# A change to a kernel

A Trainium2 kernel in Tile for eight cores. Each change is traced through the code before it is run; then its result is given, and at the end why.

## The inputs

From the reference program:

~~~python
D_MODEL = 1024
BATCH = 1
SEQ = 1024
DEPTH = 1
N_META = 16
BLOCK = 128
META_PAD = BLOCK - N_META
RET_HEADS = 4
RET_DK = D_MODEL // 8
RET_DV = D_MODEL // 4
DIFF_HEADS = 8
DIFF_HD = D_MODEL // 16
DIFF_VD = 2 * DIFF_HD
CONV_WIDTH = D_MODEL
CONV_K = 3
N_BRANCH = 3
BRANCH_W = D_MODEL
D_FF = 4 * D_MODEL
EPS = 1e-6
NEG_INF = -1e30
IN_WIDTHS = (RET_HEADS * RET_DK, RET_HEADS * RET_DK, RET_HEADS * RET_DV, RET_HEADS * RET_DV,
             2 * DIFF_HEADS * DIFF_HD, 2 * DIFF_HEADS * DIFF_HD, DIFF_HEADS * DIFF_VD,
             CONV_WIDTH, CONV_WIDTH, CONV_WIDTH, N_BRANCH * D_MODEL)
D_IN = sum(IN_WIDTHS)
kernel_name = "hybrid_retention_diffattn_shortconv_block"
_drawn_inputs = setup_float32
def setup_float32(seed: int = 0) -> dict:
    key = jax.random.key(0)
    ks = jax.random.split(key, 13)
    nrm = jax.random.normal
    f32 = jnp.float32
    return {
        "x": nrm(ks[0], (BATCH, SEQ, D_MODEL), f32),
        "meta_tokens": nrm(ks[1], (N_META, D_MODEL), f32),
        "norm1_w": 1.0 + 0.02 * nrm(ks[2], (DEPTH, D_MODEL), f32),
        "w_in": nrm(ks[3], (DEPTH, D_MODEL, D_IN), f32) * D_MODEL ** -0.5,
        "conv_w": nrm(ks[4], (DEPTH, CONV_K, CONV_WIDTH), f32) * CONV_K ** -0.5,
        "diff_lambda": 0.1 * nrm(ks[5], (DEPTH, 4, DIFF_HD), f32),
        "diff_subln_w": 1.0 + 0.02 * nrm(ks[6], (DEPTH, DIFF_VD), f32),
        "w_branch": nrm(ks[7], (DEPTH, N_BRANCH, BRANCH_W, D_MODEL), f32) * BRANCH_W ** -0.5,
        "w_out": nrm(ks[8], (DEPTH, D_MODEL, D_MODEL), f32) * D_MODEL ** -0.5,
        "norm2_w": 1.0 + 0.02 * nrm(ks[9], (DEPTH, D_MODEL), f32),
        "w_up": nrm(ks[10], (DEPTH, D_MODEL, D_FF), f32) * D_MODEL ** -0.5,
        "w_down": nrm(ks[11], (DEPTH, D_FF, D_MODEL), f32) * D_FF ** -0.5,
        "final_norm_w": 1.0 + 0.02 * nrm(ks[12], (D_MODEL,), f32),
    }
def setup_float32(seed=0):
    import zlib
    import numpy as np
    out = dict(_drawn_inputs(seed))
    spreads = {}
    factors = {'diff_subln_w': 7.148, 'norm2_w': 3.545, 'final_norm_w': 2.875}
    for name, (base, spread) in spreads.items():
        noise = np.random.default_rng([zlib.crc32(name.encode()), seed]).standard_normal(out[name].shape)
        drawn = base * np.exp(spread * noise) if base else spread * noise
        out[name] = __import__('jax').numpy.asarray(drawn.astype(out[name].dtype))
    for name, factor in factors.items():
        out[name] = (out[name] * factor).astype(out[name].dtype)
    return out
def setup_inputs():
    return {k: jnp.asarray(v).astype(jnp.bfloat16) for k, v in setup_float32(0).items()}
~~~

## The kernel

This version passes the check below.

~~~python
import numpy as np
import ml_dtypes
import concourse.bass as bass
import concourse.tile as tile
from concourse import mybir
BF = mybir.dt.bfloat16
F32 = mybir.dt.float32
ACT = mybir.ActivationFunctionType
ALU = mybir.AluOpType
AX = mybir.AxisListType
T = 1040
NM = 16
EPS = 1e-6
NB = 8
GRP = [list(range(8))]
def input_shard_spec():
    return {"conv_w": (None, None, ("core_a", "core_b", "hbm"))}
def _consts():
    bf = ml_dtypes.bfloat16
    sq = np.zeros((128, 256), np.float32)
    sq[:, 0:128] = np.eye(128)
    q = np.arange(128)
    sq[:, 128:256] = np.where(q[:, None] >= q[None, :], 0.0, -1e30)
    pos = np.arange(T, dtype=np.float64)
    kaug = np.zeros((8, 2, T), np.float64)
    for h in range(8):
        slope = 2.0 ** (-(h + 1))
        kaug[h, 0] = slope * 32 * (pos // 32)
        kaug[h, 1] = slope * (pos % 32)
    ret = np.zeros((8, 128, 260), np.float32)
    i = np.arange(128, dtype=np.float64)
    for c in range(8):
        h = c // 2
        lg = np.log1p(-np.exp2(-5.0 - h))
        d = i[None, :] - i[:, None]
        ret[c, :, 0:128] = np.where(d >= 0, np.exp(lg * np.maximum(d, 0)), 0.0)
        ret[c, :, 128:256] = np.exp(lg * (i + 1.0))[None, :]
        ret[c, :, 256] = np.exp(lg * (127.0 - i))
        ret[c, :, 257] = np.exp(lg * 128.0)
        ret[c, 0:16, 258] = np.exp(lg * (127.0 - np.arange(112, 128)))
    return sq.astype(bf), kaug.astype(bf), ret
def kernel(tc, ins, outs):
    nc = tc.nc
    out = outs[0]
    x = ins["x"]
    w_in = ins["w_in"]
    sq_np, kaug_np, ret_np = _consts()
    sq_d = nc.inline_tensor(sq_np, name="c_sq")
    kaug_d = nc.inline_tensor(kaug_np, name="c_kaug")
    ret_d = nc.inline_tensor(ret_np, name="c_ret")
    with tc.tile_pool(name="cst", bufs=1) as cst, \
         tc.tile_pool(name="xch", bufs=1) as xch, \
         tc.tile_pool(name="wst2", bufs=1) as wst2:
        sq = cst.tile([128, 256], BF, name="sq")
        ident = sq[:, 0:128]
        mbias = sq[:, 128:256]
        rows = cst.tile([32, 128], BF, name="rows")
        colw = cst.tile([128, 32], F32, name="colw")
        mhalf = cst.tile([128, 1], F32, name="mhalf")
        ones = cst.tile([128, 128], BF, name="ones")
        gin = xch.tile([128, 8, 3, 128], BF, name="gin")
        din = xch.tile([128, 8, 128], BF, name="din")
        cin = xch.tile([128, 8, 128], BF, name="cin")
        rin = xch.tile([128, 8, 2, 128], BF, name="rin")
        def big():
            return wst2.tile([128, 8, 1024], BF, name="big", tag="big", bufs=5)
        nc.gpsimd.memset(mhalf[:], -0.5)
        nc.gpsimd.memset(ones[:], 1.0 / 256)
        def rstd_of(pool, ms, p, tag):
            r = pool.tile([128, 1], F32, name=tag, tag=tag, bufs=4)
            nc.gpsimd.tensor_tensor(r[0:p], ms, mhalf[0:p, 0:1], ALU.pow)
            return r
        with tc.tile_pool(name="s1", bufs=1) as s1, \
             tc.tile_pool(name="ps", bufs=1, space=bass.MemoryType.PSUM) as ps, \
             tc.collective(replica_groups=GRP, shared_outs=[gin[:], din[:], cin[:], rin[:]], sems=4) as cc:
            sem_g, sem_d, sem_c, sem_r = cc.sems
            def proj_ps():
                return ps.tile([128, 512], F32, name="pj", tag="pj", bufs=2)
            def tr_ps(tag="trp"):
                return ps.tile([128, 1024], BF, name="trp", tag=tag, bufs=2)
            def xtile(name):
                return s1.tile([128, T], BF, name=name, tag="xt", bufs=9)
            nc.scalar.dma_start(out=sq[:], in_=sq_d[:, :])
            xt = [xtile("xt") for t in range(9)]
            for t in (1, 2, 0, 3, 4):
                src = ins["meta_tokens"][:, :] if t == 0 else x[0, (t - 1) * 128:t * 128, :]
                nc.sync.dma_start(out=xt[t][0:(NM if t == 0 else 128), 0:1024], in_=src)
            nc.scalar.dma_start(out=rows[0:8, :], in_=ins["norm1_w"][0, :].rearrange("(k p) -> k p", p=128))
            pid = nc.sync.partition_id()
            odd = pid % 2
            off = pid * 128
            hoff = (pid // 2) * 128
            wv = w_in[0].rearrange("(k p) n -> p k n", p=128)
            def wtile(cols, n=128, tag="w", bufs=5):
                w = s1.tile([128, 8, n], BF, name="w", tag=tag, bufs=bufs)
                for i, (o, b, sz) in enumerate(cols):
                    at = sum(c[2] for c in cols[:i])
                    nc.sync.dma_start(out=w[:, :, at:at + sz], in_=wv[:, :, bass.ds(o + b, sz)])
                return w
            w_dq = wtile([(off, 3072, 128)])
            w_dk = wtile([(off, 4096, 128)])
            kq = [s1.tile([128, T], BF, name=f"kq{m}") for m in range(2)]
            qq = [s1.tile([128, 1024], BF, name=f"qq{m}") for m in range(2)]
            w_v = wtile([(off, 1024, 128), (off, 5120, 128)], 256, "wv", 1)
            for t in range(5, 9):
                nc.sync.dma_start(out=xt[t][:, 0:1024], in_=x[0, (t - 1) * 128:t * 128, :])
            w_rq = wtile([(hoff, 0, 128)])
            w_rk = wtile([(hoff, 512, 128)])
            for m in range(2):
                nc.gpsimd.memset(qq[m][64:66, :], 1.0)
                nc.sync.dma_start(out=kq[m][64:66, :], in_=kaug_d[bass.ds(pid, 1), :, :].rearrange("a r t -> (a r) t"))
            lamt = s1.tile([128, 256], BF, name="lamt")
            nc.sync.dma_start(out=lamt[:], in_=ins["diff_lambda"][0].rearrange("a b -> (a b)").partition_broadcast(128))
            nc.sync.dma_start(out=rows[8:16, :], in_=ins["norm2_w"][0, :].rearrange("(k p) -> k p", p=128))
            nc.sync.dma_start(out=rows[16:19, :], in_=ins["conv_w"][0, :, :])
            nc.sync.dma_start(out=rows[19:20, :], in_=ins["diff_subln_w"][:, :])
            rc = s1.tile([128, 260], F32, name="rc")
            nc.sync.dma_start(out=rc[:], in_=ret_d[bass.ds(pid, 1), :, :].rearrange("a p n -> (a p) n"))
            w_rg = wtile([(off, 2048, 128)])
            w_g = wtile([(pid * 384, 9216, 384)], 384, "wg", 1)
            w_cc = wtile([(off, 7168, 128)])
            w_cx = wtile([(off, 8192, 128)])
            w_cb = wtile([(off, 6144, 128)])
            wbr = {}
            for b in (1, 0, 2):
                wbr[b] = big()
                nc.sync.dma_start(out=wbr[b][:], in_=ins["w_branch"][0, b].rearrange("(k p) n -> p k n", p=128))
            wout = big()
            nc.sync.dma_start(out=wout[:], in_=ins["w_out"][0].rearrange("(k p) n -> p k n", p=128))
            wupv = ins["w_up"][0].rearrange("(k p) n -> p k n", p=128)
            wdnv = ins["w_down"][0].rearrange("(k p) n -> p k n", p=128)
            wup = [big()]
            nc.sync.dma_start(out=wup[0][:], in_=wupv[:, :, 0:1024])
            cps = tr_ps()
            nc.tensor.transpose(cps[:, 0:8], rows[0:8, :], ident[0:8, 0:8])
            nc.vector.tensor_copy(colw[:, 0:8], cps[:, 0:8])
            n1 = [colw[:, k:k + 1] for k in range(8)]
            cw = [colw[:, 16 + k:17 + k] for k in range(3)]
            sub_w = colw[:, 19:20]
            hT = s1.tile([128, 8, T], BF, name="hT")
            def norm_tile(t):
                p = NM if t == 0 else 128
                junk = s1.tile([128, T], BF, name="junk", tag="P", bufs=4)
                ss = s1.tile([128, 1], F32, name="ss", tag="ss", bufs=4)
                if t % 2 == 1:
                    nc.scalar.activation(junk[0:p, 0:1024], xt[t][0:p, 0:1024], ACT.Square, accum_out=ss[0:p])
                else:
                    nc.vector.scalar_tensor_tensor(junk[0:p, 0:1024], xt[t][0:p, 0:1024], 1.0, xt[t][0:p, 0:1024],
                                                   op0=ALU.mult, op1=ALU.mult, accum_out=ss[0:p])
                nc.vector.tensor_scalar(ss[0:p], ss[0:p], 1.0 / 1024, EPS, op0=ALU.mult, op1=ALU.add)
                rs = rstd_of(s1, ss[0:p], p, "rs")
                nc.vector.tensor_scalar_mul(xt[t][0:p, 0:1024], xt[t][0:p, 0:1024], rs[0:p])
            TR_TAGS = ["trp", "sp", "ov"]
            ntr = [0]
            def trans_tiles(ts, c0):
                n = sum(NM if t == 0 else 128 for t in ts)
                per = 1024 // max(n, 128)
                for k0 in range(0, 8, per):
                    pt = tr_ps(TR_TAGS[ntr[0] % 3])
                    ntr[0] += 1
                    for k in range(k0, k0 + per):
                        for i, t in enumerate(ts):
                            p = NM if t == 0 else 128
                            o = (k - k0) * (1024 // per) + i * 128
                            nc.tensor.transpose(pt[:, o:o + p], xt[t][0:p, k * 128:(k + 1) * 128], ident[0:p, 0:p])
                    for k in range(k0, k0 + per):
                        o = (k - k0) * (1024 // per)
                        if k % 2 == 0:
                            nc.vector.tensor_scalar_mul(hT[:, k, c0:c0 + n], pt[:, o:o + n], n1[k])
                        else:
                            nc.scalar.activation(hT[:, k, c0:c0 + n], pt[:, o:o + n], ACT.Copy, scale=n1[k])
            for t in (1, 2, 0, 3, 4):
                norm_tile(t)
            trans_tiles([1, 2, 3, 4], NM)
            trans_tiles([0], 0)
            for t in range(5, 9):
                norm_tile(t)
            trans_tiles([5, 6, 7, 8], NM + 512)
            META, H0, H1 = (0, NM), (NM, 512), (NM + 512, 512)
            def projT(w, chunks, evac, wo=0):
                for (c0, n) in chunks:
                    pt = proj_ps()
                    for k in range(8):
                        nc.tensor.matmul(pt[:, 0:n], lhsT=w[:, k, wo:wo + 128], rhs=hT[:, k, c0:c0 + n],
                                         start=(k == 0), stop=(k == 7))
                    evac(pt, c0, n)
            def ev_dq(pt, c0, n):
                nc.scalar.mul(qq[0][0:64, c0 - NM:c0 - NM + n], pt[0:64, 0:n], 0.125)
                nc.vector.tensor_scalar_mul(qq[1][0:64, c0 - NM:c0 - NM + n], pt[64:128, 0:n], 0.125)
            def ev_dk(pt, c0, n):
                nc.vector.tensor_copy(kq[0][0:64, c0:c0 + n], pt[0:64, 0:n])
                nc.scalar.copy(kq[1][0:64, c0:c0 + n], pt[64:128, 0:n])
            V = s1.tile([128, 9, 256], BF, name="V")
            def projV(t):
                p = NM if t == 0 else 128
                c0 = 0 if t == 0 else NM + (t - 1) * 128
                pt = proj_ps()
                for k in range(8):
                    nc.tensor.matmul(pt[0:p, 0:256], lhsT=hT[:, k, c0:c0 + p], rhs=w_v[:, k, :], start=(k == 0), stop=(k == 7))
                nc.any.tensor_copy(V[0:p, t, :], pt[0:p, 0:256])
            qT = qdT = kT = kd = None
            qT, qdT, kT, kd = xtile("qT"), xtile("qdT"), xtile("kT"), xtile("kd")
            intraT = rc[:, 0:128]
            qdec = rc[:, 128:256]
            def ev_rq(pt, c0, n):
                a = c0 - NM
                nc.scalar.copy(qT[:, a:a + n], pt[:, 0:n])
                nc.vector.tensor_mul(qdT[:, a:a + n].rearrange("p (c i) -> p c i", i=128),
                                     pt[:, 0:n].rearrange("p (c i) -> p c i", i=128),
                                     qdec.unsqueeze(1).to_broadcast([128, n // 128, 128]))
            def ev_rk(pt, c0, n):
                nc.scalar.mul(kT[:, c0:c0 + n], pt[:, 0:n], 128.0 ** -0.5)
            projT(w_dq, [H0], ev_dq)
            projT(w_dk, [META, H0], ev_dk)
            for t in range(5):
                projV(t)
            projT(w_dq, [H1], ev_dq)
            projT(w_dk, [H1], ev_dk)
            for t in range(5, 9):
                projV(t)
            cps = tr_ps()
            nc.tensor.transpose(cps[:, 0:20], rows[0:20, :], ident[0:20, 0:20])
            nc.vector.tensor_copy(colw[:, 8:20], cps[:, 8:20])
            lamp = s1.tile([128, 2, 64], F32, name="lamp")
            lams = s1.tile([128, 4], F32, name="lams")
            lt = lamt[:].rearrange("p (a b c) -> p a b c", a=2, b=2)
            nc.vector.tensor_mul(lamp[:], lt[:, :, 0, :], lt[:, :, 1, :])
            nc.vector.reduce_sum(lams[:, 0:2], lamp[:], axis=AX.X)
            nc.scalar.activation(lams[:, 0:2], lams[:, 0:2], ACT.Exp)
            nc.vector.tensor_sub(lams[:, 2:3], lams[:, 1:2], lams[:, 0:1])
            nc.vector.tensor_scalar_add(lams[:, 2:3], lams[:, 2:3], -0.2)
            nlam = lams[:, 2:3]
            dsend = s1.tile([128, 8, 128], BF, name="dsend", tag="xt", bufs=9)
            bnds = [0, 400, 912, 1040]
            def attn_block(b):
                n = NM + 128 * (b + 1)
                P = []
                s1t = []
                for m in range(2):
                    S = s1.tile([128, T], F32, name="S", tag="S", bufs=2)
                    mx = s1.tile([128, 4], F32, name="mx", tag="mx", bufs=4)
                    nch = 0
                    for ci in range(3):
                        lo, hi = bnds[ci], min(bnds[ci + 1], n)
                        if lo >= n:
                            break
                        nch += 1
                        sp = ps.tile([128, 512], F32, name="sp", tag="sp", bufs=2)
                        last = hi == n
                        nc.tensor.matmul(sp[:, 0:hi - lo], lhsT=qq[m][0:66, b * 128:(b + 1) * 128], rhs=kq[m][0:66, lo:hi],
                                         start=True, stop=not last)
                        if last:
                            nc.tensor.matmul(sp[:, n - 128 - lo:n - lo], lhsT=ident, rhs=mbias, start=False, stop=True)
                        nc.vector.tensor_scalar(S[:, lo:hi], sp[:, 0:hi - lo], 1.0, -3.0e38, op0=ALU.mult, op1=ALU.max,
                                                accum_out=mx[:, ci:ci + 1])
                    nmx = s1.tile([128, 1], F32, name="nmx", tag="nmx", bufs=4)
                    nc.vector.tensor_reduce(nmx[:], mx[:, 0:nch], axis=AX.X, op=ALU.max, negate=True)
                    Pm = s1.tile([128, T], BF, name="P", tag="P", bufs=4)
                    sm = s1.tile([128, 1], F32, name="sm", tag="sm", bufs=6)
                    nc.scalar.activation(Pm[:, 0:n], S[:, 0:n], ACT.Exp, bias=nmx[:], accum_out=sm[:])
                    P.append(Pm)
                    s1t.append(sm)
                cf = s1.tile([128, 4], F32, name="cf", tag="cf", bufs=3)
                nc.vector.reciprocal(cf[:, 0:1], s1t[1][:])
                nc.vector.scalar_tensor_tensor(cf[:, 1:2], s1t[0][:], nlam, cf[:, 0:1], op0=ALU.mult, op1=ALU.mult)
                A = s1.tile([128, T], BF, name="A", tag="A", bufs=2)
                nc.vector.scalar_tensor_tensor(A[:, 0:n], P[1][:, 0:n], cf[:, 1:2], P[0][:, 0:n], op0=ALU.mult, op1=ALU.add)
                AT = s1.tile([128, 9, 128], BF, name="AT", tag="AT", bufs=2)
                pt = tr_ps()
                for kb in range(b + 1):
                    nc.tensor.transpose(pt[:, kb * 128:(kb + 1) * 128], A[:, NM + kb * 128:NM + (kb + 1) * 128], ident)
                ptm = tr_ps()
                nc.tensor.transpose(ptm[0:NM, 0:128], A[:, 0:NM], ident)
                nc.any.tensor_copy(AT[:, 0:b + 1, :].rearrange("p a c -> p (a c)"), pt[:, 0:(b + 1) * 128])
                nc.any.tensor_copy(AT[0:NM, 8, :], ptm[0:NM, 0:128])
                ov = ps.tile([128, 512], F32, name="ov", tag="ov", bufs=2)
                nc.tensor.matmul(ov[:, 0:128], lhsT=AT[0:NM, 8, :], rhs=V[0:NM, 0, 128:256], start=True, stop=False)
                for kb in range(b + 1):
                    nc.tensor.matmul(ov[:, 0:128], lhsT=AT[:, kb, :], rhs=V[:, kb + 1, 128:256], start=False, stop=kb == b)
                oj = s1.tile([128, 128], BF, name="oj", tag="oj", bufs=2)
                nc.scalar.activation(oj[:], ov[:, 0:128], ACT.Square, accum_out=cf[:, 2:3])
                nc.vector.scalar_tensor_tensor(cf[:, 3:4], s1t[0][:], EPS, s1t[0][:], op0=ALU.mult, op1=ALU.mult)
                nc.vector.scalar_tensor_tensor(cf[:, 2:3], cf[:, 2:3], 1.0 / 128, cf[:, 3:4], op0=ALU.mult, op1=ALU.add)
                rs = rstd_of(s1, cf[:, 2:3], 128, "rsd")
                on = s1.tile([128, 128], BF, name="on", tag="on", bufs=2)
                nc.vector.tensor_scalar(on[:], ov[:, 0:128], rs[:], 0.8, op0=ALU.mult, op1=ALU.mult)
                po = tr_ps()
                nc.tensor.transpose(po[:, 0:128], on[:], ident)
                nc.vector.tensor_scalar_mul(dsend[:, b, :], po[:, 0:128], sub_w)
            rsend = s1.tile([128, 8, 2, 128], BF, name="rsend")
            state = [None]
            def kdec(t0, t1):
                pk = tr_ps()
                for t in range(t0, t1):
                    p = NM if t == 0 else 128
                    c0 = 0 if t == 0 else NM + (t - 1) * 128
                    nc.tensor.transpose(pk[0:p, (t - t0) * 128:(t - t0 + 1) * 128], kT[:, c0:c0 + p], ident)
                f0 = t0
                if t0 == 0:
                    nc.vector.tensor_scalar_mul(kd[0:NM, 0:128], pk[0:NM, 0:128], rc[0:NM, 258:259])
                    f0 = 1
                nc.vector.tensor_scalar_mul(kd[:, f0 * 128:t1 * 128], pk[:, (f0 - t0) * 128:(t1 - t0) * 128], rc[:, 256:257])
            def ret_chunk(c):
                pkv = NM if c == 0 else 128
                kv = ps.tile([128, 512], F32, name="ov", tag="ov", bufs=2)
                nc.tensor.matmul(kv[:, 0:128], lhsT=kd[0:pkv, c * 128:(c + 1) * 128], rhs=V[0:pkv, c, 0:128], start=True, stop=True)
                stn = s1.tile([128, 128], F32, name="st", tag="st", bufs=2)
                if c == 0:
                    nc.vector.tensor_copy(stn[:], kv[:, 0:128])
                else:
                    nc.vector.scalar_tensor_tensor(stn[:], state[0][:], rc[:, 257:258], kv[:, 0:128], op0=ALU.mult, op1=ALU.add)
                state[0] = stn
                sb = s1.tile([128, 128], BF, name="sb", tag="sb", bufs=2)
                nc.gpsimd.tensor_copy(sb[:], stn[:])
                sc = ps.tile([128, 512], F32, name="ov", tag="ov", bufs=2)
                nc.tensor.matmul(sc[:, 0:128], lhsT=kT[:, NM + c * 128:NM + (c + 1) * 128], rhs=qT[:, c * 128:(c + 1) * 128],
                                 start=True, stop=True)
                scm = s1.tile([128, 128], BF, name="scm", tag="scm", bufs=2)
                nc.vector.tensor_mul(scm[:], sc[:, 0:128], intraT)
                yp = ps.tile([128, 512], F32, name="ov", tag="ov", bufs=2)
                nc.tensor.matmul(yp[:, 0:128], lhsT=V[:, c + 1, 0:128], rhs=scm[:], start=True, stop=False)
                nc.tensor.matmul(yp[:, 0:128], lhsT=sb[:], rhs=qdT[:, c * 128:(c + 1) * 128], start=False, stop=True)
                nc.any.tensor_copy(rsend[:, c, 0, :], yp[:, 0:128])
            for b in range(2):
                attn_block(b)
            projT(w_rq, [H0], ev_rq)
            projT(w_rk, [META, H0], ev_rk)
            kdec(0, 5)
            for b in range(2, 4):
                attn_block(b)
                ret_chunk(2 * (b - 2))
                ret_chunk(2 * (b - 2) + 1)
            projT(w_rq, [H1], ev_rq)
            projT(w_rk, [H1], ev_rk)
            kdec(5, 8)
            for b in range(4, 6):
                attn_block(b)
                ret_chunk(2 * (b - 2))
                ret_chunk(2 * (b - 2) + 1)
            def ev_rg(pt, c0, n):
                b0 = (c0 - NM) // 128
                th = s1.tile([128, 512], F32, name="th", tag="th", bufs=2)
                nc.scalar.activation(th[:, 0:n], pt[:, 0:n], ACT.Tanh, scale=0.5)
                nc.vector.scalar_tensor_tensor(rsend[:, b0:b0 + 4, 1, :], th[:, 0:n].rearrange("p (s f) -> p s f", s=4), 1.0,
                                               pt[:, 0:n].rearrange("p (s f) -> p s f", s=4), op0=ALU.add, op1=ALU.mult)
            projT(w_rg, [H0, H1], ev_rg)
            cc.remote_dma_broadcast_einops(rin[:].rearrange("p s a f -> p s (a f)"), rsend[:].rearrange("p s a f -> p s (a f)"),
                                           remote_sem=sem_r, rearrange="R p S f -> S p R f")
            for b in range(6, 8):
                attn_block(b)
            cc.remote_dma_broadcast_einops(din[:], dsend[:], remote_sem=sem_d, rearrange="R p S f -> S p R f")
            gsend = s1.tile([128, 8, 3, 128], BF, name="gsend")
            for gi in range(3):
                def ev_g(pt, c0, n, gi=gi):
                    th = s1.tile([128, 512], F32, name="th", tag="th", bufs=2)
                    nc.scalar.activation(th[:, 0:n], pt[:, 0:n], ACT.Tanh, scale=0.5)
                    b0 = (c0 - NM) // 128
                    nc.vector.tensor_scalar(gsend[:, b0:b0 + 4, gi, :], th[:].rearrange("p (s f) -> p s f", s=4), 0.5, 0.5,
                                            op0=ALU.mult, op1=ALU.add)
                projT(w_g, [H0, H1], ev_g, wo=gi * 128)
            cc.remote_dma_broadcast_einops(gin[:].rearrange("p s a f -> p s (a f)"), gsend[:].rearrange("p s a f -> p s (a f)"),
                                           remote_sem=sem_g, rearrange="R p S f -> S p R f")
            ccs, u, y0, y1 = xtile("ccs"), xtile("u"), xtile("y0"), xtile("y1")
            csend = s1.tile([128, 8, 128], BF, name="csend", tag="xt", bufs=9)
            def ev_cc(pt, c0, n):
                nc.scalar.copy(ccs[:, c0:c0 + n], pt[:, 0:n])
            projT(w_cc, [META, H0, H1], ev_cc)
            def ev_cx(pt, c0, n):
                nc.vector.tensor_mul(u[:, c0:c0 + n], pt[:, 0:n], ccs[:, c0:c0 + n])
            projT(w_cx, [META, H0, H1], ev_cx)
            y2 = xtile("y2")
            nc.vector.tensor_scalar_mul(y0[:, 0:1024], u[:, NM - 2:NM - 2 + 1024], cw[0])
            nc.vector.scalar_tensor_tensor(y1[:, 0:1024], u[:, NM - 1:NM - 1 + 1024], cw[1], y0[:, 0:1024], op0=ALU.mult, op1=ALU.add)
            nc.vector.scalar_tensor_tensor(y2[:, 0:1024], u[:, NM:NM + 1024], cw[2], y1[:, 0:1024], op0=ALU.mult, op1=ALU.add)
            cflat = csend[:].rearrange("p s f -> p (s f)")
            def ev_cb(pt, c0, n):
                nc.vector.tensor_mul(cflat[:, c0 - NM:c0 - NM + n], pt[:, 0:n], y2[:, c0 - NM:c0 - NM + n])
            projT(w_cb, [H0, H1], ev_cb)
            cc.remote_dma_broadcast_einops(cin[:], csend[:], remote_sem=sem_c, rearrange="R p S f -> S p R f")
            cc.wait_inc(sem_r, 16, acquire=[rin[:]])
            cc.wait_inc(sem_d, 16, acquire=[din[:]])
            cc.wait_inc(sem_g, 16, acquire=[gin[:]])
            cc.wait_inc(sem_c, 16, acquire=[cin[:]])
        with tc.tile_pool(name="s2w", bufs=1, reuse_waits="tile") as s2w, \
             tc.tile_pool(name="s2", bufs=1, reuse_waits="tile") as s2, \
             tc.tile_pool(name="ps2", bufs=1, space=bass.MemoryType.PSUM) as ps2:
            wdn = []
            for i in range(4):
                w = s2w.tile([128, 8, 1024], BF, name=f"late{i}")
                if i < 3:
                    nc.sync.dma_start(out=w[:], in_=wupv[:, :, (i + 1) * 1024:(i + 2) * 1024])
                    wup.append(w)
                else:
                    nc.sync.dma_start(out=w[:], in_=wdnv[:, 0:8, :])
                    wdn.append(w)
                if i == 0:
                    xr = s2.tile([128, 1024], BF, name="xr")
                    fnw = s2.tile([128, 1024], BF, name="fnw")
                    nc.sync.dma_start(out=xr[:], in_=x[0, bass.ds(off, 128), :])
                    nc.sync.dma_start(out=fnw[:], in_=ins["final_norm_w"][:].partition_broadcast(128))
            for i in range(1, 4):
                w = big()
                nc.sync.dma_start(out=w[:], in_=wdnv[:, i * 8:(i + 1) * 8, :])
                wdn.append(w)
            def pb():
                return ps2.tile([128, 512], F32, name="pb", tag="pb", bufs=4)
            ginf = gin[:].rearrange("p s a f -> p (s a f)")
            acc = s2.tile([128, 1024], F32, name="acc")
            mT = s2.tile([128, 8, 128], BF, name="mT")
            mTf = mT[:].rearrange("p k f -> p (k f)")
            def branch(bi, b, act):
                for jh in range(2):
                    pt = pb()
                    for jj in range(4):
                        j = jh * 4 + jj
                        for k in range(8):
                            nc.tensor.matmul(pt[:, jj * 128:(jj + 1) * 128], lhsT=wbr[b][:, k, j * 128:(j + 1) * 128],
                                             rhs=act[:, k, :], start=(k == 0), stop=(k == 7))
                    sl = slice(jh * 512, (jh + 1) * 512)
                    g = ginf[:, b * 1024 + jh * 512:b * 1024 + (jh + 1) * 512]
                    if bi == 0:
                        nc.vector.tensor_mul(acc[:, sl], pt[:], g)
                    else:
                        tm = s2.tile([128, 512], F32, name="tm", tag="tm", bufs=2)
                        nc.vector.tensor_mul(tm[:], pt[:], g)
                        nc.vector.tensor_add((mTf if bi == 2 else acc)[:, sl], tm[:], acc[:, sl])
            ret = s2.tile([128, 8, 128], BF, name="ret")
            yc = s2.tile([128, 8, 128], BF, name="yc")
            ysq = s2.tile([128, 8, 128], BF, name="ysq", tag="h2")
            rsl = s2.tile([128, 512], F32, name="rsl")
            rv = rin[:].rearrange("p (h e) a f -> p e a h f", e=2)
            ycv = yc[:].rearrange("p (h e) f -> p e h f", e=2)
            yqv = ysq[:].rearrange("p (h e) f -> p e h f", e=2)
            rev = ret[:].rearrange("p (h e) f -> p e h f", e=2)
            def v4(t):
                return t[:].rearrange("p (h f) -> p h f", h=4)
            pm = pb()
            for e in range(2):
                nc.tensor.matmul(pm[:], lhsT=ones[:], rhs=rv[:, e, 0], start=(e == 0), stop=(e == 1))
            for e in range(2):
                nc.vector.tensor_sub(ycv[:, e], rv[:, e, 0], v4(pm))
                nc.scalar.activation(yqv[:, e], ycv[:, e], ACT.Square)
            pv = pb()
            for e in range(2):
                nc.tensor.matmul(pv[:], lhsT=ones[:], rhs=yqv[:, e], start=(e == 0), stop=(e == 1))
            nc.vector.tensor_scalar(rsl[:], pv[:], EPS, None, op0=ALU.add)
            nc.gpsimd.tensor_tensor(rsl[:], rsl[:], mhalf[:].to_broadcast([128, 512]), ALU.pow)
            for e in range(2):
                nc.vector.scalar_tensor_tensor(ycv[:, e], ycv[:, e], 0.5, v4(rsl), op0=ALU.mult, op1=ALU.mult)
                nc.vector.tensor_mul(rev[:, e], ycv[:, e], rv[:, e, 1])
            branch(0, 1, din)
            branch(1, 0, ret)
            branch(2, 2, cin)
            x1 = s2.tile([128, 1024], F32, name="x1")
            h2 = s2.tile([128, 1024], BF, name="h2", tag="h2")
            h2T = s2.tile([128, 8, 128], BF, name="h2T")
            sst = s2.tile([128, 12], F32, name="sst")
            jk = s2.tile([128, 512], BF, name="jk", tag="jk", bufs=2)
            for j in range(2):
                sl = slice(j * 512, (j + 1) * 512)
                pt = pb()
                for k in range(8):
                    nc.tensor.matmul(pt[:], lhsT=mT[:, k, :], rhs=wout[:, k, sl], start=(k == 0), stop=(k == 7))
                nc.vector.tensor_add(h2[:, sl], pt[:], xr[:, sl])
                nc.vector.tensor_add(x1[:, sl], pt[:], xr[:, sl])
                pt2 = ps2.tile([128, 1024], BF, name="pt2", tag="pt2", bufs=2)
                for k in range(4):
                    nc.tensor.transpose(pt2[:, k * 128:(k + 1) * 128], h2[:, j * 512 + k * 128:j * 512 + (k + 1) * 128], ident)
                for k in range(4):
                    kk = j * 4 + k
                    if k % 2 == 0:
                        nc.vector.tensor_scalar_mul(h2T[:, kk, :], pt2[:, k * 128:(k + 1) * 128], colw[:, 8 + kk:9 + kk])
                    else:
                        nc.scalar.activation(h2T[:, kk, :], pt2[:, k * 128:(k + 1) * 128], ACT.Copy, scale=colw[:, 8 + kk:9 + kk])
            for j in range(2):
                nc.scalar.activation(jk[:], x1[:, j * 512:(j + 1) * 512], ACT.Square, accum_out=sst[:, j:j + 1])
            nc.vector.tensor_add(sst[:, 2:3], sst[:, 0:1], sst[:, 1:2])
            nc.vector.tensor_scalar(sst[:, 2:3], sst[:, 2:3], 1.0 / 1024, EPS, op0=ALU.mult, op1=ALU.add)
            nc.vector.reciprocal(sst[:, 3:4], sst[:, 2:3])
            uT = s2.tile([128, 32, 128], BF, name="uT")
            for f4 in range(8):
                pt = pb()
                for fi in range(4):
                    f = f4 * 4 + fi
                    for k in range(8):
                        nc.tensor.matmul(pt[:, fi * 128:(fi + 1) * 128], lhsT=wup[f // 8][:, k, (f % 8) * 128:(f % 8 + 1) * 128],
                                         rhs=h2T[:, k, :], start=(k == 0), stop=(k == 7))
                rl = s2.tile([128, 512], F32, name="rl", tag="rl", bufs=2)
                nc.scalar.activation(rl[:], pt[:], ACT.Relu)
                nc.vector.tensor_mul(uT[:, f4 * 4:(f4 + 1) * 4, :].rearrange("p a c -> p (a c)"), rl[:], rl[:])
            x2 = s2.tile([128, 1024], F32, name="x2")
            parts = [(0, 512), (512, 256), (768, 256)]
            for pi, (c0, n) in enumerate(parts):
                pd = ps2.tile([128, 512], F32, name="pd", tag="pd", bufs=2)
                for f in range(32):
                    nc.tensor.matmul(pd[:, 0:n], lhsT=uT[:, f, :], rhs=wdn[f // 8][:, f % 8, c0:c0 + n], start=(f == 0), stop=(f == 31))
                nc.vector.scalar_tensor_tensor(x2[:, c0:c0 + n], pd[:, 0:n], sst[:, 3:4], x1[:, c0:c0 + n], op0=ALU.mult, op1=ALU.add)
                jk = s2.tile([128, 512], BF, name="jk", tag="jk", bufs=2)
                nc.scalar.activation(jk[:, 0:n], x2[:, c0:c0 + n], ACT.Square, accum_out=sst[:, 4 + pi:5 + pi])
            nc.vector.tensor_scalar(sst[:, 7:8], sst[:, 4:5], sst[:, 5:6], EPS * 1024, op0=ALU.add, op1=ALU.add)
            nc.vector.tensor_scalar(sst[:, 8:9], sst[:, 7:8], sst[:, 6:7], 1.0 / 1024, op0=ALU.add, op1=ALU.mult)
            rs3 = rstd_of(s2, sst[:, 8:9], 128, "rs3")
            fo = s2.tile([128, 1024], BF, name="fo")
            nc.vector.scalar_tensor_tensor(fo[:], x2[:], rs3[:], fnw[:], op0=ALU.mult, op1=ALU.mult)
            ev = big()
            with tc.collective(replica_groups=GRP, shared_outs=[ev[:]], sems=1) as c2:
                (recv,) = c2.sems
                c2.remote_dma_broadcast_einops(ev[:], fo[:], remote_sem=recv, repeat="R p f -> S p R f")
                c2.wait_inc(recv, 16, acquire=[ev[:]])
            nc.sync.dma_start(out=out[0].rearrange("(r p) f -> p r f", p=128), in_=ev[:])
~~~

## The check

Each version is built for the chip and then run in the instruction-level simulator with its race detector on. The run must end, and the outputs must be finite and agree with the reference within bounds. A version can fail by a data race, a semaphore race, a deadlock, NaN or inf, wrong values, a read of memory that it has not written, or a refusal by the build. The simulator fills memory that was never written with NaN and refuses most reads of bytes that still belong to an earlier tile. Tile gives a tile its slot at its first write; tiles of one tag take their slots in the order in which the code first writes them, while other ready work may be reordered; a deadlock over slots is found when the kernel is built.

## Change 1, to the kernel above

~~~diff
--- before.py
+++ after.py
@@ -1,3 +1,4 @@
+import contextlib
 import numpy as np
 import ml_dtypes
 import concourse.bass as bass
@@ -50,7 +51,8 @@
     ret_d = nc.inline_tensor(ret_np, name="c_ret")
     with tc.tile_pool(name="cst", bufs=1) as cst, \
          tc.tile_pool(name="xch", bufs=1) as xch, \
-         tc.tile_pool(name="wst2", bufs=1) as wst2:
+         tc.tile_pool(name="wst2", bufs=1) as wst2, \
+         contextlib.ExitStack() as ctx:
         sq = cst.tile([128, 256], BF, name="sq")
         ident = sq[:, 0:128]
         mbias = sq[:, 128:256]
@@ -70,18 +72,22 @@
             r = pool.tile([128, 1], F32, name=tag, tag=tag, bufs=4)
             nc.gpsimd.tensor_tensor(r[0:p], ms, mhalf[0:p, 0:1], ALU.pow)
             return r
-        with tc.tile_pool(name="s1", bufs=1) as s1, \
+        with tc.tile_pool(name="sB", bufs=1, side="right") as sB, \
              tc.tile_pool(name="ps", bufs=1, space=bass.MemoryType.PSUM) as ps, \
              tc.collective(replica_groups=GRP, shared_outs=[gin[:], din[:], cin[:], rin[:]], sems=4) as cc:
             sem_g, sem_d, sem_c, sem_r = cc.sems
+            poolA = tc.tile_pool(name="sA", bufs=1, side="left")
+            s1 = poolA.__enter__()
             def proj_ps():
                 return ps.tile([128, 512], F32, name="pj", tag="pj", bufs=2)
             def tr_ps(tag="trp"):
                 return ps.tile([128, 1024], BF, name="trp", tag=tag, bufs=2)
             def xtile(name):
-                return s1.tile([128, T], BF, name=name, tag="xt", bufs=9)
+                return s1.tile([128, T], BF, name=name, tag="xt", bufs=5)
+            def xtileB(name):
+                return sB.tile([128, T], BF, name=name, tag="xtb", bufs=4)
             nc.scalar.dma_start(out=sq[:], in_=sq_d[:, :])
-            xt = [xtile("xt") for t in range(9)]
+            xt = [xtile("xt") if t < 5 else xtileB("xt") for t in range(9)]
             for t in (1, 2, 0, 3, 4):
                 src = ins["meta_tokens"][:, :] if t == 0 else x[0, (t - 1) * 128:t * 128, :]
                 nc.sync.dma_start(out=xt[t][0:(NM if t == 0 else 128), 0:1024], in_=src)
@@ -91,8 +97,8 @@
             off = pid * 128
             hoff = (pid // 2) * 128
             wv = w_in[0].rearrange("(k p) n -> p k n", p=128)
-            def wtile(cols, n=128, tag="w", bufs=5):
-                w = s1.tile([128, 8, n], BF, name="w", tag=tag, bufs=bufs)
+            def wtile(cols, n=128, tag="w", bufs=3, pool=s1):
+                w = pool.tile([128, 8, n], BF, name="w", tag=tag, bufs=bufs)
                 for i, (o, b, sz) in enumerate(cols):
                     at = sum(c[2] for c in cols[:i])
                     nc.sync.dma_start(out=w[:, :, at:at + sz], in_=wv[:, :, bass.ds(o + b, sz)])
@@ -117,10 +123,10 @@
             rc = s1.tile([128, 260], F32, name="rc")
             nc.sync.dma_start(out=rc[:], in_=ret_d[bass.ds(pid, 1), :, :].rearrange("a p n -> (a p) n"))
             w_rg = wtile([(off, 2048, 128)])
-            w_g = wtile([(pid * 384, 9216, 384)], 384, "wg", 1)
-            w_cc = wtile([(off, 7168, 128)])
-            w_cx = wtile([(off, 8192, 128)])
-            w_cb = wtile([(off, 6144, 128)])
+            w_g = wtile([(pid * 384, 9216, 384)], 384, "wg", 1, sB)
+            w_cc = wtile([(off, 7168, 128)], 128, "wc", 3, sB)
+            w_cx = wtile([(off, 8192, 128)], 128, "wc", 3, sB)
+            w_cb = wtile([(off, 6144, 128)], 128, "wc", 3, sB)
             wbr = {}
             for b in (1, 0, 2):
                 wbr[b] = big()
@@ -137,7 +143,7 @@
             n1 = [colw[:, k:k + 1] for k in range(8)]
             cw = [colw[:, 16 + k:17 + k] for k in range(3)]
             sub_w = colw[:, 19:20]
-            hT = s1.tile([128, 8, T], BF, name="hT")
+            hT = sB.tile([128, 8, T], BF, name="hT")
             def norm_tile(t):
                 p = NM if t == 0 else 128
                 junk = s1.tile([128, T], BF, name="junk", tag="P", bufs=4)
@@ -230,7 +236,7 @@
             nc.vector.tensor_sub(lams[:, 2:3], lams[:, 1:2], lams[:, 0:1])
             nc.vector.tensor_scalar_add(lams[:, 2:3], lams[:, 2:3], -0.2)
             nlam = lams[:, 2:3]
-            dsend = s1.tile([128, 8, 128], BF, name="dsend", tag="xt", bufs=9)
+            dsend = s1.tile([128, 8, 128], BF, name="dsend", tag="xt", bufs=5)
             bnds = [0, 400, 912, 1040]
             def attn_block(b):
                 n = NM + 128 * (b + 1)
@@ -339,7 +345,7 @@
                 ret_chunk(2 * (b - 2) + 1)
             def ev_rg(pt, c0, n):
                 b0 = (c0 - NM) // 128
-                th = s1.tile([128, 512], F32, name="th", tag="th", bufs=2)
+                th = sB.tile([128, 512], F32, name="th", tag="th", bufs=2)
                 nc.scalar.activation(th[:, 0:n], pt[:, 0:n], ACT.Tanh, scale=0.5)
                 nc.vector.scalar_tensor_tensor(rsend[:, b0:b0 + 4, 1, :], th[:, 0:n].rearrange("p (s f) -> p s f", s=4), 1.0,
                                                pt[:, 0:n].rearrange("p (s f) -> p s f", s=4), op0=ALU.add, op1=ALU.mult)
@@ -349,10 +355,18 @@
             for b in range(6, 8):
                 attn_block(b)
             cc.remote_dma_broadcast_einops(din[:], dsend[:], remote_sem=sem_d, rearrange="R p S f -> S p R f")
-            gsend = s1.tile([128, 8, 3, 128], BF, name="gsend")
+            poolA.__exit__(None, None, None)
+            s2w = ctx.enter_context(tc.tile_pool(name="s2w", bufs=1, side="left", reuse_waits="tile"))
+            late = []
+            for i in range(4):
+                w = s2w.tile([128, 8, 1024], BF, name=f"late{i}")
+                nc.sync.dma_start(out=w[:], in_=wupv[:, :, (i + 1) * 1024:(i + 2) * 1024] if i < 3 else wdnv[:, 0:8, :])
+                late.append(w)
+            wup += late[0:3]
+            gsend = sB.tile([128, 8, 3, 128], BF, name="gsend")
             for gi in range(3):
                 def ev_g(pt, c0, n, gi=gi):
-                    th = s1.tile([128, 512], F32, name="th", tag="th", bufs=2)
+                    th = sB.tile([128, 512], F32, name="th", tag="th", bufs=2)
                     nc.scalar.activation(th[:, 0:n], pt[:, 0:n], ACT.Tanh, scale=0.5)
                     b0 = (c0 - NM) // 128
                     nc.vector.tensor_scalar(gsend[:, b0:b0 + 4, gi, :], th[:].rearrange("p (s f) -> p s f", s=4), 0.5, 0.5,
@@ -360,15 +374,15 @@
                 projT(w_g, [H0, H1], ev_g, wo=gi * 128)
             cc.remote_dma_broadcast_einops(gin[:].rearrange("p s a f -> p s (a f)"), gsend[:].rearrange("p s a f -> p s (a f)"),
                                            remote_sem=sem_g, rearrange="R p S f -> S p R f")
-            ccs, u, y0, y1 = xtile("ccs"), xtile("u"), xtile("y0"), xtile("y1")
-            csend = s1.tile([128, 8, 128], BF, name="csend", tag="xt", bufs=9)
+            ccs, u, y0, y1 = xtileB("ccs"), xtileB("u"), xtileB("y0"), xtileB("y1")
+            csend = sB.tile([128, 8, 128], BF, name="csend", tag="xtb", bufs=4)
             def ev_cc(pt, c0, n):
                 nc.scalar.copy(ccs[:, c0:c0 + n], pt[:, 0:n])
             projT(w_cc, [META, H0, H1], ev_cc)
             def ev_cx(pt, c0, n):
                 nc.vector.tensor_mul(u[:, c0:c0 + n], pt[:, 0:n], ccs[:, c0:c0 + n])
             projT(w_cx, [META, H0, H1], ev_cx)
-            y2 = xtile("y2")
+            y2 = xtileB("y2")
             nc.vector.tensor_scalar_mul(y0[:, 0:1024], u[:, NM - 2:NM - 2 + 1024], cw[0])
             nc.vector.scalar_tensor_tensor(y1[:, 0:1024], u[:, NM - 1:NM - 1 + 1024], cw[1], y0[:, 0:1024], op0=ALU.mult, op1=ALU.add)
             nc.vector.scalar_tensor_tensor(y2[:, 0:1024], u[:, NM:NM + 1024], cw[2], y1[:, 0:1024], op0=ALU.mult, op1=ALU.add)
@@ -381,23 +395,13 @@
             cc.wait_inc(sem_d, 16, acquire=[din[:]])
             cc.wait_inc(sem_g, 16, acquire=[gin[:]])
             cc.wait_inc(sem_c, 16, acquire=[cin[:]])
-        with tc.tile_pool(name="s2w", bufs=1, reuse_waits="tile") as s2w, \
-             tc.tile_pool(name="s2", bufs=1, reuse_waits="tile") as s2, \
+        with tc.tile_pool(name="s2", bufs=1, side="right", reuse_waits="tile") as s2, \
              tc.tile_pool(name="ps2", bufs=1, space=bass.MemoryType.PSUM) as ps2:
-            wdn = []
-            for i in range(4):
-                w = s2w.tile([128, 8, 1024], BF, name=f"late{i}")
-                if i < 3:
-                    nc.sync.dma_start(out=w[:], in_=wupv[:, :, (i + 1) * 1024:(i + 2) * 1024])
-                    wup.append(w)
-                else:
-                    nc.sync.dma_start(out=w[:], in_=wdnv[:, 0:8, :])
-                    wdn.append(w)
-                if i == 0:
-                    xr = s2.tile([128, 1024], BF, name="xr")
-                    fnw = s2.tile([128, 1024], BF, name="fnw")
-                    nc.sync.dma_start(out=xr[:], in_=x[0, bass.ds(off, 128), :])
-                    nc.sync.dma_start(out=fnw[:], in_=ins["final_norm_w"][:].partition_broadcast(128))
+            xr = s2.tile([128, 1024], BF, name="xr")
+            fnw = s2.tile([128, 1024], BF, name="fnw")
+            nc.sync.dma_start(out=xr[:], in_=x[0, bass.ds(off, 128), :])
+            nc.sync.dma_start(out=fnw[:], in_=ins["final_norm_w"][:].partition_broadcast(128))
+            wdn = late[3:]
             for i in range(1, 4):
                 w = big()
                 nc.sync.dma_start(out=w[:], in_=wdnv[:, i * 8:(i + 1) * 8, :])
@@ -427,7 +431,7 @@
             ret = s2.tile([128, 8, 128], BF, name="ret")
             yc = s2.tile([128, 8, 128], BF, name="yc")
             ysq = s2.tile([128, 8, 128], BF, name="ysq", tag="h2")
-            rsl = s2.tile([128, 512], F32, name="rsl")
+            rsl = s2.tile([128, 4], F32, name="rsl")
             rv = rin[:].rearrange("p (h e) a f -> p e a h f", e=2)
             ycv = yc[:].rearrange("p (h e) f -> p e h f", e=2)
             yqv = ysq[:].rearrange("p (h e) f -> p e h f", e=2)
@@ -441,12 +445,18 @@
                 nc.vector.tensor_sub(ycv[:, e], rv[:, e, 0], v4(pm))
                 nc.scalar.activation(yqv[:, e], ycv[:, e], ACT.Square)
             pv = pb()
+            for h in range(4):
+                for e in range(2):
+                    nc.tensor.matmul(pv[:, h:h + 1], lhsT=ysq[:, 2 * h + e, :], rhs=ones[:, 0:1], start=(e == 0), stop=(e == 1))
+            nc.vector.tensor_scalar(rsl[:, 0:4], pv[:, 0:4], EPS, None, op0=ALU.add)
+            nc.gpsimd.tensor_tensor(rsl[:, 0:4], rsl[:, 0:4], mhalf[:].to_broadcast([128, 4]), ALU.pow)
+            dg = s2.tile([128, 4, 128], BF, name="dg")
+            for h in range(4):
+                nc.vector.tensor_scalar_mul(dg[:, h, :], ident, rsl[:, h:h + 1])
+            rb = pb()
+            nc.tensor.matmul(rb[:], lhsT=ones[:], rhs=dg[:].rearrange("p h f -> p (h f)"), start=True, stop=True)
             for e in range(2):
-                nc.tensor.matmul(pv[:], lhsT=ones[:], rhs=yqv[:, e], start=(e == 0), stop=(e == 1))
-            nc.vector.tensor_scalar(rsl[:], pv[:], EPS, None, op0=ALU.add)
-            nc.gpsimd.tensor_tensor(rsl[:], rsl[:], mhalf[:].to_broadcast([128, 512]), ALU.pow)
-            for e in range(2):
-                nc.vector.scalar_tensor_tensor(ycv[:, e], ycv[:, e], 0.5, v4(rsl), op0=ALU.mult, op1=ALU.mult)
+                nc.vector.scalar_tensor_tensor(ycv[:, e], ycv[:, e], 128.0, v4(rb), op0=ALU.mult, op1=ALU.mult)
                 nc.vector.tensor_mul(rev[:, e], ycv[:, e], rv[:, e, 1])
             branch(0, 1, din)
             branch(1, 0, ret)
~~~

### Trace

1. The diff, hunk by hunk.
 - `contextlib.ExitStack() as ctx` joins the outer `with`, after `wst2`.
 - `s1` becomes pool `sA` on the left, entered by hand. `sB` is new, on the right.
 - Tag `xt` drops from 9 to 5 slots. New tag `xtb` in `sB` has 4 slots, and x tiles 5 to 8 go there.
 - `wtile` defaults to 3 slots of tag `w` in `s1`. `w_g` goes to `sB`, and `w_cc`, `w_cx`, `w_cb` go to tag `wc`, 3 slots, in `sB`.
 - `hT`, `th` and `gsend` move to `sB`. `dsend` stays in `s1` with `bufs=5`.
 - `poolA.__exit__` now comes after the `din` send. `s2w` opens on the left there and loads four `late` tiles.
 - The conv tiles and `csend` use `xtb`.
 - `s2` opens on the right. `xr` and `fnw` are loaded first, and `wdn = late[3:]`.
 - `rsl` shrinks to [128,4]. One-column matmuls, `dg` and PSUM tile `rb` replace the wide variance path.

2. Tag `xt`, 5 slots. The first five writes are x tiles 0 to 4. Next come `dsend` in `attn_block(0)`, then `qT`, `qdT`, `kT`, `kd`. The x tiles are last read in `trans_tiles([1, 2, 3, 4], NM)` and `trans_tiles([0], 0)`, before any later tile is written. Five late tiles meet five freed slots.

3. Tag `xtb`, 4 slots. Tiles 5 to 8 end at `trans_tiles([5, 6, 7, 8], NM + 512)`. The write order is then `ccs`, `u`, `y0`, `y1`, `y2`, `csend`. `y2` needs the slot of `ccs`, last read by `ev_cx`, whose three chunks come earlier. `csend` needs the slot of `u` or `y0`; `y0` is last read by the `y1` instruction and `u` by the `y2` instruction. Neither release depends on the newcomer, so no cycle forms.

4. Tag `w`, 3 slots, five tiles: `w_dq`, `w_dk`, `w_rq`, `w_rk`, `w_rg`. Does `w_rk` hold the sync queue before something its release needs? It waits for `projT(w_dq, [H1], ev_dq)`, which needs `hT`, hence x tiles 5 to 8, and these loads precede `w_rq` in the code. `w_v` is also loaded earlier. The rows `kq[m][64:66]`, `lamt`, `rows[8:20]` and `rc` come after `w_rk` in the code, but are first read after the H1 projections (`cps` with `rows[0:20]`, then attention). `w_rg` waits for `projT(w_dk, [H1], ev_dk)`, whose evacuations write only rows 0:64 of `kq`. Closed. In `sB`, `wc` has three tiles in three slots.

5. Names after `poolA.__exit__`. `ev_g` uses `sB`; `projT` reads `hT` and `w_g` in `sB`; the conv code uses `xtileB`; `cw` and `ident` are in `cst`. `attn_block`, `ret_chunk` and `rc` are not used again. `pool=s1` is evaluated after `s1` is bound. No dead tile is read.

6. Reuse of `sA` by `late0` to `late3`. `rsend` and `dsend` are sources of remote sends issued just before the exit. The load must wait until those sends have read their source. The two sends name both tiles as operands, so their releases depend on them as accessors. How the collective reports local read completion is not printed, and no verdict rests on it. Destinations `rin` and `din` lie in `xch` and are untouched.

7. Order of pools. On the left, `sA` closes before `s2w` opens. `ctx` closes `s2w` before `wst2`. On the right, `sB` closes before `s2`. `wup` becomes one `big` tile plus `late[0:3]`, four entries for `f // 8` in 0..3. `wdn` is one late tile plus three bigs, also four. Correct.

8. New variance path. `pv[:, h:h+1]` sums `ysq[:, 2h+e, :]` transposed times 1/256 over e = 0, 1: a per-token mean over 256 channels, matching the old value. The four column groups share a bank, but each finishes before the next starts, and the Trainium skill's PSUM page says a clearing matmul drops bits and keeps data. `rsl[:, h]` is rstd per token. `dg` is its diagonal in bf16. `rb` is rstd/256 on every partition, and times 128.0 it is 0.5·rstd, as before. The bf16 rounding of rstd is of the same size as the other roundings.

9. Legality there. The GpSimd pow touches only SBUF (`rsl`, `mhalf`). `scalar_tensor_tensor` has one PSUM input, `v4(rb)`, and `ycv` from SBUF. `pm`, `pv`, `rb` fit `pb`'s 4 slots. Closed.

10. Space, second phase, bytes per partition, 32-byte padding. `cst`: 512+256+128+32+256 = 1184. `xch`: 6144+2048+2048+4096 = 14336. `wst2`: 5·16384 = 81920. Sum 97440. The SBUF page of the Trainium skill gives 224 − 16 ≈ 208 KiB usable, 212992, leaving 115552. `s2w` takes 65536, leaving 50016. `sB` (47488, next step) fits beside it. `s2`: xr, fnw, mT, ret, yc, h2, h2T, fo 8·2048 = 16384; acc, x1, x2 12288; tm and rl 8192; uT 8192; jk 2048; dg 1024; rsl 32, sst 64, rs3 128. Sum 48352. It fits.

11. Space, first phase: `sA` and `sB` live together. `sB`: xtb 8320, wg 6144, wc 6144, hT 16640, th 4096, gsend 6144 = 47488. `sA`: xt 10400, w 6144, wv 4096, kq 4160, qq 4096, lamt 512, rc 1056 gives 30464. P 8320, ss and rs 256, V 4608, lamp and lams 544 gives 44192. S 8320, mx 128, nmx 128, sm 192, cf 96 gives 53056. A 4160, AT 4608, oj 512, rsd 128, on 512 gives 62976. rsend 4096, st 1024, sb 512, scm 512 gives 69120.

12. Sum 69120 + 47488 = 116608 against 115552: over by 1056. Does the old kernel fit by the same count? Old `s1` had nine xt and five w slots; the new pair has nine (5+4) and six (3+3). The only growth is one weight slot, 2048, so the old total is 114560, 992 under. The old second phase, with `rsl` 2048 and no `dg`, is 49344 against 50016, also under. The limit agrees with the passing code in both phases.

13. Could padding explain the excess? Dropping all padding saves 16 for `rc`, 28 on each of 23 [128,1] slots including `mhalf`, and 16 on each of 8 four-column slots: 788. The excess is still 268. The page's figure is approximate, so this depends on the true limit being close to 208 KiB.

14. Weighing. Slot order, reuse, indices and the new arithmetic close. The riskiest access otherwise is `late` over `rsend` and `dsend`, ordered by their releases. The fault met first is at build: left and right pools together need about 1 KiB more than is usable while both are open. The likely outcome is a refusal for lack of SBUF space, with doubt only over the exact limit.

Verdict before the run: the build refuses it (chance of passing: 36 in 100).

### Result

The version was refused by the build.

~~~text
ValueError: Not enough space for pool "sA" with 67.5 kb per partition, max_allocated=0 in MemoryType.SB. There was 66.3125 kb per partition left
Pool allocated at kernel.py:97
~~~

## Trying a fix

Steps 11 and 12 found it: "sA" asks for 67.5 kb, exactly their 69120 bytes, while 66.3125 kb, or 67904 bytes, was left beside `sB`. A repair must free 1216 bytes; letting both `th` sites share the idle 2080-byte `xtb` slots frees 4096 and keeps early loading.

~~~diff
--- before.py
+++ after.py
@@ -346,5 +346,5 @@
             def ev_rg(pt, c0, n):
                 b0 = (c0 - NM) // 128
-                th = sB.tile([128, 512], F32, name="th", tag="th", bufs=2)
+                th = sB.tile([128, 512], F32, name="th", tag="xtb", bufs=4)
                 nc.scalar.activation(th[:, 0:n], pt[:, 0:n], ACT.Tanh, scale=0.5)
                 nc.vector.scalar_tensor_tensor(rsend[:, b0:b0 + 4, 1, :], th[:, 0:n].rearrange("p (s f) -> p s f", s=4), 1.0,
@@ -367,5 +367,5 @@
             for gi in range(3):
                 def ev_g(pt, c0, n, gi=gi):
-                    th = sB.tile([128, 512], F32, name="th", tag="th", bufs=2)
+                    th = sB.tile([128, 512], F32, name="th", tag="xtb", bufs=4)
                     nc.scalar.activation(th[:, 0:n], pt[:, 0:n], ACT.Tanh, scale=0.5)
                     b0 = (c0 - NM) // 128
~~~

`sB` falls from 47488 to 43392 bytes, so `sA` fits with 2880 spare. Eight `th` tiles come between x tiles 5 to 8 and `ccs`; each waits only for readers earlier in the code, so no slot cycle forms. The refusal may have hidden a fault in closing `sA` inside the open collective, where `late0` to `late3` reuse bytes of `dsend` and `rsend`. That remains the main risk. Chance of passing: 82 in 100.

The patched version passed the check.

The run confirms that the freed bytes let both pools fit, and that closing `sA` inside the open collective raises no fault in the check; the patched version was not run on a chip. The patch cures the fault for the check. Both hunks ran only together. It gives up the separate `th` ring, so `ccs` and the later conv tiles now follow the eight `th` tiles in the slot order of `xtb`.

## Why change 1 failed

The rule comes from the message: a pool must fit in what the pools already open leave. Before the change one `s1` held nine `xt` and five `w` slots in 114560 bytes, against the 115392 that the message implies for the pair. The split kept nine x slots but made six weight slots of 2048 bytes each, and the old margin of 832 bytes could not hold the sixth.

On a chip. The build refuses this version, so no program exists and nothing reaches a chip.

The trace in hindsight. Steps 11 and 12 decided it, by the right cause. Step 12's "over by 1056" is false: the shortage is 1216. The 160 bytes lie in step 10's "leaving 115552", where the message implies 115392 if `sB` is 47488; what occupies them is not printed. Step 12's "992 under" becomes 832 under. Step 13's "The excess is still 268" becomes 1216 − 788 = 428, and since the message's sum for `sA` is the padded one, the doubt over padding is settled, as is the doubt over the exact limit. Step 6 rested on unprinted release behaviour of the collective; the patched version leaves that access unchanged and passed. Step 3's write order for `xtb` holds for the failing version; in the patched version eight `th` tiles come before `ccs`, and no cycle formed.

To carry over. When one pool is split into two that are open together, recount every tag's slots on both sides: a ring divided in two can gain a slot, and the build refuses the pool when that slot is larger than the space left.
